# A change to a kernel

A Trainium2 kernel in raw Bass. Each change is traced through the code before it is run; then its result is given, and at the end why.

## The inputs

From the reference program:

~~~python
D_MODEL = 1024
BATCH = 1
SEQ = 512
DEPTH = 1
D_MIX = D_MODEL
A_HEADS = 8
A_HEAD_DIM = 64
A_WIDTH = A_HEADS * A_HEAD_DIM
IDX_HEADS = 8
IDX_DIM = 32
TOPK_MAX = 256
B_HEADS = 8
B_NOPE_DIM = 64
B_ROPE_DIM = 32
B_V_DIM = 64
B_WIDTH = B_HEADS * B_V_DIM
Q_LORA = 256
KV_LORA = 128
ROPE_THETA = 10000.0
Q_BLOCK = 128
DEEPNORM_ALPHA = (2 * DEPTH) ** 0.25
DEEPNORM_BETA = (8 * DEPTH) ** -0.25
LN_EPS = 1e-5
RMS_EPS = 1e-6
IN_SPLITS = (A_WIDTH, A_WIDTH, A_WIDTH, A_WIDTH, IDX_HEADS * IDX_DIM, IDX_DIM, IDX_HEADS,
             Q_LORA, KV_LORA, B_ROPE_DIM, B_WIDTH)
D_IN = sum(IN_SPLITS)
kernel_name = "hymba_dsa_mla_deepnorm_layer"
_drawn_inputs = setup_inputs
def setup_inputs(seed: int = 0) -> dict:
    key = jax.random.key(seed)
    ks = jax.random.split(key, 10)
    x = jax.random.normal(ks[0], (BATCH, SEQ, D_MODEL), jnp.float32)
    positions = jnp.broadcast_to(jnp.arange(SEQ, dtype=jnp.int32), (BATCH, SEQ))
    col_scale = jnp.concatenate([
        jnp.ones((2 * A_WIDTH,), jnp.float32),
        jnp.full((A_WIDTH,), DEEPNORM_BETA, jnp.float32),
        jnp.ones((D_IN - 3 * A_WIDTH,), jnp.float32)])
    w_in = jax.random.normal(ks[1], (DEPTH, D_MODEL, D_IN), jnp.float32) * (D_MODEL ** -0.5) * col_scale
    q_norm_g = 1.0 + 0.01 * jax.random.normal(ks[2], (DEPTH, Q_LORA), jnp.float32)
    w_uq = jax.random.normal(ks[3], (DEPTH, Q_LORA, B_HEADS * (B_NOPE_DIM + B_ROPE_DIM)), jnp.float32) * (Q_LORA ** -0.5)
    kv_norm_g = 1.0 + 0.01 * jax.random.normal(ks[4], (DEPTH, KV_LORA), jnp.float32)
    ukv_scale = jnp.concatenate([jnp.ones((B_NOPE_DIM,), jnp.float32),
                                 jnp.full((B_V_DIM,), DEEPNORM_BETA, jnp.float32)])
    w_ukv = (jax.random.normal(ks[5], (DEPTH, KV_LORA, B_HEADS, B_NOPE_DIM + B_V_DIM), jnp.float32)
             * (KV_LORA ** -0.5) * ukv_scale).reshape(DEPTH, KV_LORA, B_HEADS * (B_NOPE_DIM + B_V_DIM))
    w_out = jax.random.normal(ks[6], (DEPTH, D_MIX, D_MODEL), jnp.float32) * (D_MIX ** -0.5) * DEEPNORM_BETA
    ln_g = 1.0 + 0.01 * jax.random.normal(ks[7], (DEPTH, D_MODEL), jnp.float32)
    ln_b = 0.01 * jax.random.normal(ks[8], (DEPTH, D_MODEL), jnp.float32)
    return {"x": x, "positions": positions, "w_in": w_in, "q_norm_g": q_norm_g,
            "w_uq": w_uq, "kv_norm_g": kv_norm_g, "w_ukv": w_ukv, "w_out": w_out,
            "ln_g": ln_g, "ln_b": ln_b}
def setup_inputs(seed=0):
    import zlib
    import numpy as np
    out = dict(_drawn_inputs(seed))
    spreads = {}
    factors = {'q_norm_g': 8.0, 'w_uq': 3.33, 'kv_norm_g': 8.0, 'ln_g': 5.73, 'ln_b': 5.982}
    for name, (base, spread) in spreads.items():
        noise = np.random.default_rng([zlib.crc32(name.encode()), seed]).standard_normal(out[name].shape)
        drawn = base * np.exp(spread * noise) if base else spread * noise
        out[name] = __import__('jax').numpy.asarray(drawn.astype(out[name].dtype))
    for name, factor in factors.items():
        out[name] = (out[name] * factor).astype(out[name].dtype)
    return out
~~~

## The kernel

This version passes the check below. Parts that the changes do not touch are left out, as marked.

~~~python
import numpy as np
import concourse.bass as bass
from concourse import mybir
from contextlib import ExitStack
P = 128
SEQ, D_MODEL = 512, 1024
TT = SEQ // P
KT = D_MODEL // P
A_HEADS, A_DIM = 8, 64
A_WIDTH = A_HEADS * A_DIM
IDX_HEADS, IDX_DIM = 8, 32
TOP_K = min(256, SEQ // 4)
B_HEADS, NOPE, ROPE_D, V_DIM = 8, 64, 32, 64
B_QK = NOPE + ROPE_D
Q_LORA, KV_LORA = 256, 128
QL_T = Q_LORA // P
ALPHA = 2 ** 0.25
LN_EPS, RMS_EPS = 1e-5, 1e-6
BANK = 512
FREQ_A, FREQ_B = A_DIM // 2, ROPE_D // 2
NEG = -3.0e38
TAKEN = -3.3e38
def build(nc, x, xT, positions, pos_row, freqs, w_in, q_norm_g, w_uq, kv_norm_g, w_ukv, w_out, ln_g, ln_b, out):
    f32, f32r, i32 = mybir.dt.float32, mybir.dt.float32r, mybir.dt.int32
    ACT, ALU = mybir.ActivationFunctionType, mybir.AluOpType
# ... lines 26 to 32 stand in the diff
    w_in_v = w_in.rearrange("(k p) c -> p k c", p=P)
# ... lines 34 to 41 stand in the diff
    SPLIT_LOADS = [q for q in range(KT) if FRONT[2 * q][0] != FRONT[2 * q + 1][0]]
    LOADS = [None if q in SPLIT_LOADS else w_cols(*FRONT[2 * q], FRONT[2 * q][1] + 2) for q in range(KT)]
    LOADS += [w_cols(g, 2 * q, 2 * q + 2) for g in range(G_Q, NG) for q in range(KT // 2)]
    C_UQN = 2 * len(LOADS)
    LOADS.append((w_uq_v[:, :, 0:B_HEADS * NOPE], B_HEADS * NOPE))
    C_UQP = 2 * len(LOADS)
    LOADS.append((w_uq_v[:, :, B_HEADS * NOPE:B_HEADS * B_QK], B_HEADS * ROPE_D))
    C_UKN = 2 * len(LOADS)
    C_UKV = C_UKN + 1
    LOADS.append((w_ukv_v, BANK))
    C_OUT = 2 * len(LOADS)
    LOADS += [(w_out_v[:, k], BANK) for k in range(KT)]
    RING = 8
    RPAIR = RING // 2
    def width(c):
# ... lines 57 to 63 stand in the diff
    NU_A = TT * HEADS
    NU = 2 * NU_A
    NPASS = 2 * TT
    BLOCKS = [(0, 3), (1, 2)]
    A_RANK = [v for block in BLOCKS for v in block]
# ... lines 69 to 99 left out
    PIECES = [[slice(0, BANK), slice(BANK, D_MODEL)]] * (TT - 1) + [[slice(0, BANK), slice(BANK, BANK + BANK // 2),
# ... lines 101 to 105 left out
    x_hi = sb("x_hi", 0, [P, KT, SEQ], f32r)
    x_lo = sb("x_lo", 16, [P, KT, SEQ], f32r)
    qbT = sb("qbT", 0, [B_QK, B_HEADS, SEQ])
    kaT_swap = sb("kaT_swap", 178, [P, A_HEADS, SEQ], f32r)
    w_hi = sb("w_hi", 32, [P, RING, BANK], f32r)
    w_lo = sb("w_lo", 48, [P, RING, BANK], f32r)
    wo_hi = sb("wo_hi", 32, [P, KT, 2, BANK], f32r)
    w_raw = sb("w_raw", 64, [P, RING, BANK])
# ... lines 114 to 126 left out
    tmp = sb("tmp", 94, [P, 2, BANK])
# ... lines 128 to 131 left out
    ik_st = sb("ik_st", 110, [P, TT, 4, IDX_DIM])
# ... lines 133 to 141 left out
    pos_rows = sb("pos_rows", 180, [P, SEQ], i32)
    ang_rows = sb("ang_rows", 182, [P, SEQ])
    turns_rows = sb("turns_rows", 184, [P, SEQ])
# ... lines 145 to 151 left out
    idx_tok = sb("idx_tok", 138, [P, TT, N_IDX])
    lat_tok = sb("lat_tok", 143, [P, TT, N_LAT])
# ... lines 154 to 163 left out
    rope_tmp = sb("rope_tmp", 114, [P, 2, TT, (IDX_HEADS + 1) * IDX_DIM])
# ... lines 165 to 167 left out
    trig = sb("trig", 200.5, [P, 2, TT, FREQ_B])
    ident = sb("ident", 202, [P, P])
    kpe_tok = sb("kpe_tok", 202.5, [P, TT, ROPE_D])
    small = sb("small", 203, [P, 256])
    pos_i = sb("pos_i", 204, [P, TT], i32)
    freq_sb = sb("freq_sb", 204.25, [P, 2 + FREQ_B])
    kpe_blk = sb("kpe_blk", 204.5, [P, TT, ROPE_D])
# ... lines 175 to 185 left out
    iw, half_pi = col(TT * IDX_HEADS), col(1)
    ssq, lat_r = col(2 * TT), col(2 * TT)
# ... lines 188 to 193 left out
    with ExitStack() as ctx:
        ps = ctx.enter_context(nc.psum_tensor("ps", [P, 8, BANK], f32))
        acc, side = ps[:, 0:4], ps[:, 4:8]
# ... lines 197 to 200 left out
        first_loaded, second_loaded = sem("first_loaded"), sem("second_loaded")
        w_loaded = [sem(f"w_loaded{i}") for i in range(RPAIR)]
# ... lines 203 to 207 left out
        kpe_blocked, qpe_blocked = sem("kpe_blocked"), sem("qpe_blocked")
# ... lines 209 to 216 left out
        acc_ready = sem("acc_ready")
        side_ready = sem("side_ready")
        acc_read = [sem(f"acc_read{i}") for i in range(4)]
        side_read = [sem(f"side_read{i}") for i in range(4)]
        trig_arg_ready, trig_ready = sem("trig_arg_ready"), sem("trig_ready")
        idx_rotated, idx_hi_ready = sem("idx_rotated"), sem("idx_hi_ready")
        relu_used = sem("relu_used")
        lat_ms_ready, lat_rs_ready = sem("lat_ms_ready"), sem("lat_rs_ready")
        lat_normed, lat_hi_ready = sem("lat_normed"), sem("lat_hi_ready")
# ... lines 226 to 228 left out
        pos_rows_loaded, q_turned, k_turned = sem("pos_rows_loaded"), sem("q_turned"), sem("k_turned")
        rows_arg_ready, rows_ready = sem("rows_arg_ready"), sem("rows_ready")
# ... lines 231 to 248 left out
        F_IQ = TT
        F_IK = F_IQ + 2
        F_LOGIT = F_IK + 1
        LOGITS = [(m, (h,)) for m in (2, 3) for h in range(IDX_HEADS)] + [(1, (h, h + 4)) for h in range(4)]
        LOGITS_USED = [sum(len(heads) for m, heads in LOGITS[:i + 1]) for i in range(len(LOGITS))]
        F_LAT = F_LOGIT + len(LOGITS)
        F_END = F_LAT + QL_T + 1
        A_QPE = (NG - 1) * TT
        A_QN = A_QPE + TT
        A_KN = A_QN + 4
        A_VB = A_KN + 4
# ... lines 260 to 268 stand in the diff
            if c < N_MIXED - 1:
                eng.wait_ge(chunk_used, c + 1)
            elif c == N_MIXED - 1:
                eng.wait_ge(acc_ready, TT)
            elif c < 2 * KT - 1:
                eng.wait_ge(chunk_used, c)
            elif c == 2 * KT - 1:
                eng.wait_ge(side_ready, TT)
            elif k < KT - 1:
# ... lines 278 to 288 stand in the diff
        def out_ps(i, b):
            bank = (ps_s[:, 0], ps_s[:, 1], ps_o[:, 0])[b] if i == TT - 1 else ps_y[:, b]
            return bank[:, 0:PIECES[i][b].stop - PIECES[i][b].start]
        def held(i, b):
            return out_ps(i, b) if i == TT - 1 and b < 2 else y_of(i)[:, PIECES[i][b]]
        def by_dve(u):
            return u < NU_A and u % 2 == 0
        def wait_copied(eng, u):
            n = sum(by_dve(w) for w in range(u + 1))
            if by_dve(u):
                eng.wait_ge(probsT_copied_dve, n)
            else:
                eng.wait_ge(probsT_copied, u + 1 - n)
        def copy_free(eng, u):
            if u < NU_A:
                if last_user(u) is not None:
                    eng.wait_ge(pv_done, HEADS * (last_user(u) // HEADS + 1))
                return probsT[u][:, :]
            if u >= NU - 2 * HEADS:
                eng.wait_ge(pv_done, HEADS * (u // HEADS - 1))
            elif u >= NU_A + len(probsT_b):
                eng.wait_ge(pv_done, HEADS * ((u - len(probsT_b)) // HEADS + 1))
# ... lines 311 to 321 left out
        def oT_low(eng, i, b):
            dst = (oT0, oT1)[i % 2]
            n = SPLIT_ORDER.index((i, b))
            eng.wait_ge(oT_hi_ready, n + 1)
            if n > 0:
                eng.wait_ge(oT_lo_ready, n)
            eng.tensor_tensor(dst[:, 1, 4 * b:4 * b + 4, :], oT_src(i, b), dst[:, 0, 4 * b:4 * b + 4, :],
# ... lines 329 to 332 left out
            return [(b, k, j) for b, (k0, k1) in blocks for low in (False, True)
                    for k in range(k0, k1) for j in ((2,) if low else (0, 1))]
        @block.sync
        def _(sp):
            def load(q):
# ... lines 338 to 353 stand in the diff
            xT_v = xT.rearrange("(k p) t -> p k t", p=P)
            for q, (a, b) in enumerate(((0, 1), (1, 2), (2, 4), (4, 6), (6, 8))):
                sp.dma_start(x_raw[:, a:b, :], xT_v[:, a:b, :]).then_inc(x_loaded[q], 16)
                if q < RPAIR:
                    load(q)
            sp.dma_start(gq, q_norm_g).then_inc(norm_g_loaded, 16)
            sp.dma_start(gkv, kv_norm_g).then_inc(norm_g_loaded, 16)
            def turn(src, dst, done):
                for r in range(0, P, 2 * FREQ_A):
                    for a in range(2):
                        sp.dma_start(dst[r + FREQ_A * a:r + FREQ_A * (a + 1)],
                                     src[r + FREQ_A * (1 - a):r + FREQ_A * (2 - a)]).then_inc(done, 16)
            for q in range(RPAIR, C_OUT // 2):
                load(q)
                if q == POS_ROWS_AT:
                    sp.dma_start(pos_rows[:, :], pos_row.broadcast_to([P, SEQ])).then_inc(pos_rows_loaded, 16)
                if q == Q_TURN_AT:
                    for b in range(4):
                        wait_tok(sp, G_Q, b)
                    sp.wait_ge(relu_used, (TT - 1) * IDX_HEADS)
                    turn(qT, qT_turned, q_turned)
                if q == K_TURN_AT:
                    for b in range(4):
                        wait_tok(sp, G_K, b)
                    turn(kT, kT_turned, k_turned)
            for h in range(0, A_HEADS, 2):
                sp.wait_ge(k_low_ready, h + 2)
# ... lines 381 to 386 left out
            sp.wait_ge(kpe_blocked, 1)
            sp.wait_ge(q_low_ready, A_HEADS)
            for a in range(P // SQ):
                place(a, kbT[NOPE:B_QK, 0:1, :], kpe_blk, kpe_placed)
            def load_early(k):
                if k >= KT // 2 + 2:
                    sp.wait_ge(wo_hi_ready, 2 * WO_ORDER.index(k - 2) + 2)
                sp.dma_start(wo_early[:, k % 2], w_out_v[:, k]).then_inc(early_loaded[k % 2], 16)
            for k in range(1, KT // 2):
                load(C_OUT // 2 + k)
            sp.wait_ge(acc_ready, A_VB)
            sp.wait_ge(kpe_placed, 16 * P // SQ)
# ... lines 399 to 405 left out
            sp.wait_ge(acc_ready, A_END)
            for k in range(KT // 2 + 1, KT):
                load_early(k)
            sp.wait_ge(scores_ready, NU_A)
            for k in range(KT // 2, KT):
                sp.dma_start(wo_raw_b[:, k - KT // 2], w_out_v[:, k]).then_inc(raw_b_loaded[k - KT // 2], 16)
            sp.dma_start(lng[:, :], ln_g.broadcast_to([P, D_MODEL])).then_inc(ln_loaded, 16)
            sp.dma_start(lnb[:, :], ln_b.broadcast_to([P, D_MODEL])).then_inc(ln_loaded, 16)
            for i in range(2):
                m = ORDER[i]
                sp.dma_start(x_res[:, i, :], x[m * P:(m + 1) * P, :]).then_inc(xres_loaded[i], 16)
            for i, m in enumerate(ORDER):
                for b, cols in enumerate(PIECES[i][0:2]):
                    sp.wait_ge(y_ready, 2 * i + b + 1)
                    sp.dma_start(out[m * P:(m + 1) * P, cols], y_of(i)[:, cols]).then_inc(stored, 16)
                if i + 2 < TT:
                    m2 = ORDER[i + 2]
                    sp.dma_start(x_res[:, i, :], x[m2 * P:(m2 + 1) * P, :]).then_inc(xres_loaded[i], 16)
            sp.wait_ge(stored, 16 * sum(len(pieces) for pieces in PIECES))
        @block.gpsimd
        def _(pool):
            pool.memset(warm[:, :], 0.0).then_inc(warm_ready, 1)
            pool.memset(half_pi, float(np.pi / 2)).then_inc(half_pi_ready, 1)
# ... lines 429 to 436 left out
            def rotate_queries(i):
# ... lines 438 to 442 left out
                pool.tensor_tensor(qT_turned[:, i], qT_turned[:, i], sin_rows[:, :], ALU.mult).then_inc(q_step, 1)
                pool.tensor_tensor(qT[:, i], qT[:, i], cos_rows[:, :], ALU.mult).then_inc(q_step, 1)
                pool.wait_ge(q_step, 2 * (i + 1))
                pool.tensor_tensor(qT[:, i], qT[:, i], qT_turned[:, i], ALU.add).then_inc(q_rotated, 1)
            for c in range(C_OUT):
# ... lines 448 to 453 stand in the diff
                pool.tensor_tensor(w_lo[:, s, 0:n], w_raw[:, s, 0:n], w_hi[:, s, 0:n], ALU.subtract).then_inc(w_lo_ready, 1)
                if c == KT * (G_Q + 1) - 1:
                    pool.wait_ge(const_ready, 5)
                    pool.wait_ge(lat_ms_ready, 1)
                    pool.tensor_tensor(lat_r, lat_r, minus_half, ALU.pow).then_inc(lat_rs_ready, 1)
                if c in Q_ROTATE_AT:
                    rotate_queries(Q_ROTATE_AT.index(c))
                if Q_LOW_AT <= c < Q_LOW_AT + A_HEADS:
                    h = c - Q_LOW_AT
                    pool.wait_ge(q_hi_ready, h + 1)
                    pool.wait_ge(w_lo_ready, c + 1)
# ... lines 465 to 471 stand in the diff
                    pool.wait_ge(qpe_rotated, 2 * m)
                n = B_HEADS * ROPE_D
                src, t1, t2 = (v.rearrange("p (h a f) -> p h a f", a=2, f=FREQ_B)
                               for v in (qpe_tok[:, m, :], tmp[:, 0, 0:n], tmp[:, 1, 0:n]))
                cos, sin = (trig[:, j, m, :].unsqueeze(1).broadcast_to([P, B_HEADS, FREQ_B]) for j in (1, 0))
                for a in range(2):
                    pool.tensor_tensor(t1[:, :, a], src[:, :, a], cos, ALU.mult).then_inc(q_step, 1)
                    pool.tensor_tensor(t2[:, :, a], src[:, :, 1 - a], sin, ALU.mult).then_inc(q_step, 1)
                pool.wait_ge(q_step, 2 * (A_HEADS // 2) + 4 * (m + 1))
                pool.tensor_tensor(src[:, :, 0], t1[:, :, 0], t2[:, :, 0], ALU.subtract).then_inc(qpe_rotated, 1)
                pool.tensor_tensor(src[:, :, 1], t1[:, :, 1], t2[:, :, 1], ALU.add).then_inc(qpe_rotated, 1)
            def scale_gate_a(v):
# ... lines 484 to 486 left out
                g3 = gate[:, m, 0:A_WIDTH].rearrange("p (h d) -> p h d", h=HEADS)
                r = rinv_a[:, HEADS * (A_RANK.index(v) % 2):HEADS * (A_RANK.index(v) % 2 + 1)]
                for h in (slice(0, HEADS // 2), slice(HEADS // 2, HEADS)):
                    ins = pool.tensor_tensor(g3[:, h], g3[:, h], r[:, h].unsqueeze(2).broadcast_to([P, HEADS // 2, A_DIM]), ALU.mult)
                ins.then_inc(gate_a_scaled, 1)
            for i, k in enumerate(WO_ORDER):
# ... lines 493 to 495 left out
                if k < KT // 2:
                    pool.wait_ge(w_loaded[(C_OUT // 2 + k) % RPAIR], loaded(C_OUT + 2 * k))
                else:
                    pool.wait_ge(early_loaded[k % 2], 16 * ((k - KT // 2) // 2 + 1))
                if i == 0:
                    pool.wait_ge(acc_ready, A_VB)
                if k == 2:
                    pool.wait_ge(acc_ready, A_END)
# ... lines 504 to 511 left out
            def wo_low_b(k):
                pool.wait_ge(raw_b_loaded[k - KT // 2], 16)
                pool.wait_ge(wo_hi_ready, 2 * WO_ORDER.index(k) + 2)
                for h in range(2):
                    for cols in HALVES:
                        ins = pool.tensor_tensor(wo_lo(k, h)[:, cols], wo_raw_b[:, k - KT // 2, h, cols], wo_hi[:, k, h, cols],
# ... lines 518 to 555 left out
            cols = PIECES[TT - 1][2]
            pool.wait_ge(last_scaled, 1)
            pool.tensor_tensor(y_last[:, cols], y_last[:, cols], lnb[:, cols], ALU.add).then_inc(last_ready, 1)
        @block.scalar
        def _(act):
            act.dma_start(w_raw[:, 0:1, 0:N_IDX], w_cols(G_IDX, 0, 1)[0]).then_inc(first_loaded, 16)
            act.dma_start(pos_i[:, :], positions).then_inc(pos_loaded, 16)
            act.dma_start(freq_sb[:, :], freqs).then_inc(pos_loaded, 16)
            act.wait_ge(warm_ready, 1)
            act.activation(unused, warm[:, 0:1], ACT.Silu)
            def split_hi(c):
# ... lines 567 to 569 left out
                elif c == 2:
                    act.wait_ge(second_loaded, 16)
                else:
                    act.wait_ge(w_loaded[(c // 2) % RPAIR], loaded(c))
                dst = w_hi[:, s, 0:n]
                if c >= RING:
                    wait_chunk_used(act, c - RING)
                act.activation(dst, w_raw[:, s, 0:n], ACT.Copy).then_inc(w_hi_ready, 1)
            def evac_group(g):
                dst = {G_IDX: idx_tok, G_LAT: lat_tok, G_Q: qT, G_K: kT, G_V: va}.get(g, gate)
                off = A_WIDTH if g == G_GB else 0
                n = GROUPS[g][1]
                if g == G_GA:
                    act.wait_ge(relu_used, (TT - 1) * IDX_HEADS)
                    act.wait_ge(kpe_blocked, 1)
                    act.wait_ge(side_ready, F_LAT + QL_T + 1)
# ... lines 586 to 594 stand in the diff
            for c in range(N_MIXED):
                g, k = FRONT[c]
                if g == G_IDX and k > 0:
                    act.wait_ge(x_loaded[k if k < 2 else 1 + k // 2], 16)
                    act.activation(x_hi[:, k, :], x_raw[:, k, :], ACT.Copy).then_inc(x_hi_ready, 1)
                split_hi(c)
            def idx_high(n):
                act.wait_ge(side_ready, n + 1)
                dst = iq_hi[:, n - F_IQ, :] if n < F_IK else ik_hi[:, :]
                act.activation(dst, side[:, n % 4, 0:SEQ - P if n < F_IK else SEQ], ACT.Copy).then_inc(idx_hi_ready, 1)
            def relu_unit(i):
# ... lines 606 to 610 left out
                act.activation(relu[:, i % 4, 0:N], side[:, n % 4, 0:N], ACT.Relu, scale=IDX_DIM ** -0.5).then_inc(side_read[n % 4], 2)
# ... lines 612 to 618 left out
            def high_parts(src, dst, i, done):
                for a in range(2):
                    rows = slice(A_DIM * a, A_DIM * (a + 1))
                    act.activation(dst[rows, 2 * i + a, :], src[rows, i, :], ACT.Copy).then_inc(done, 1)
# ... lines 623 to 681 left out
            def copy_probsT(u):
                N = unit(u)[3]
                act.wait_ge(transposed, slot_of[u] + 1)
                dst = copy_free(act, u)
# ... lines 686 to 726 left out
            cols = PIECES[TT - 1][2]
# ... lines 728 to 733 left out
        def _(dve):
            count = [0]
            def step(ins):
                ins.then_inc(dve_step, 1)
                count[0] += 1
                return count[0]
            def after(ins):
                dve.wait_ge(dve_step, step(ins))
            V = nc.vector
            def x_low(k):
                dve.wait_ge(x_loaded[k if k < 2 else 1 + k // 2], 16)
                dve.wait_ge(x_hi_ready if k > 0 else x0_hi_ready, max(k, 1))
                V.tensor_tensor(x_lo[:, k, :], x_raw[:, k, :], x_hi[:, k, :], ALU.subtract).then_inc(x_lo_ready, 1)
            dve.wait_ge(x_loaded[0], 16)
            V.tensor_copy(x_hi[:, 0, :], x_raw[:, 0, :]).then_inc(x0_hi_ready, 1)
# ... lines 749 to 751 left out
            ROUND = 1.5 * 2 ** 23
            two_pi = 2 * np.pi
# ... lines 754 to 757 left out
            last = step(V.tensor_tensor(ang.rearrange("p (t f) -> p t f", t=TT), pos_i[:, :].unsqueeze(2).broadcast_to([P, TT, FREQ_B]),
                                        freq_sb[:, 2:].unsqueeze(1).broadcast_to([P, TT, FREQ_B]), ALU.mult))
            x_low(3)
            dve.wait_ge(dve_step, last)
            last = step(V.tensor_scalar(turns, ang, float(1 / two_pi), ROUND, ALU.mult, ALU.add))
            for k in range(4, KT):
                x_low(k)
            dve.wait_ge(dve_step, last)
            def reduce_angle(ang, turns, ready):
                after(V.tensor_scalar(turns, turns, ROUND, None, ALU.subtract))
                for c in (C1, C2, C3):
                    after(V.scalar_tensor_tensor(out=ang, in0=turns, scalar=-c, in1=ang, op0=ALU.mult, op1=ALU.add))
                step(V.scalar_tensor_tensor(out=turns, in0=ang, scalar=-1.0, in1=ang, op0=ALU.mult, op1=ALU.max))
                V.tensor_scalar(ang, ang, 3.1415925, -3.1415925, ALU.min, ALU.max).then_inc(ready, 1)
            reduce_angle(ang, turns, trig_arg_ready)
            def rope(dst, src, tmp_cos, tmp_sin, half, cos, sin):
                def pieces(v):
                    return v.rearrange("p t (g f) -> p t g f", f=half)
                def side_of(v, a):
                    return v.rearrange("p t (h a f) -> p t h a f", a=2, f=half)[:, :, :, a]
                step(V.tensor_tensor(pieces(tmp_cos), pieces(src), cos, ALU.mult))
                last = step(V.tensor_tensor(pieces(tmp_sin), pieces(src), sin, ALU.mult))
# ... lines 780 to 799 stand in the diff
                    src = lat_tok[:, m, a:b]
                    last = step(V.tensor_tensor_reduce(out=tmp[:, m % 2, a:b], in0=src, in1=src, scale=1.0, scalar=0.0,
                                                       op0=ALU.mult, op1=ALU.add, accum_out=ssq[:, 2 * m + j:2 * m + j + 1]))
                dve.wait_ge(dve_step, last)
            ssq2, lat_r2 = (v.rearrange("p (t j) -> p t j", j=2) for v in (ssq, lat_r))
            for j, n in enumerate((Q_LORA, KV_LORA)):
                last = step(V.tensor_scalar(lat_r2[:, :, j], ssq2[:, :, j], 1.0 / n, RMS_EPS, ALU.mult, ALU.add))
            dve.wait_ge(dve_step, last)
            dve.sem_inc(lat_ms_ready, 1)
            for n in range(F_IQ, F_LOGIT):
                hi, lo = (iq_hi[:, n - F_IQ, :], iq_lo[:, n - F_IQ, :]) if n < F_IK else (ik_hi[:, :], ik_lo[:, :])
# ... lines 811 to 824 stand in the diff
                sc = score[:, SCORE_AT[m]:SCORE_AT[m] + N]
                n = F_LOGIT + i
                dve.wait_ge(side_read[n % 4], seen(n) + 2)
                for a, h in enumerate(heads):
                    if h > 0:
                        dve.wait_ge(relu_used, LOGITS_USED[i] - len(heads) + a)
                    V.scalar_tensor_tensor(out=sc, in0=relu[:, i % 4, a * N:(a + 1) * N],
                                           scalar=iw[:, m * IDX_HEADS + h:m * IDX_HEADS + h + 1],
# ... lines 833 to 842 stand in the diff
                    if r > 0:
                        dve.wait_ge(dve_step, count[0] - 2)
                    step(V.max(top8[:, 8 * j:8 * j + 8], sc))
                for j, sc in enumerate(spans):
                    dve.wait_ge(dve_step, count[0] - 2)
                    step(V.match_replace(out=sc, in_to_replace=top8[:, 8 * j:8 * j + 8], in_values=sc, imm_value=TAKEN))
            dve.wait_ge(dve_step, count[0])
            V.tensor_scalar(score[:, :], score[:, :], TAKEN, NEG, ALU.not_equal, ALU.mult).then_inc(bias_ready, 1)
            for t in range(QL_T + 1):
                n = F_LAT + t
                dve.wait_ge(lat_hi_ready, t + 1)
                V.scalar_tensor_tensor(out=latT_lo[:, t, :], in0=side[:, n % 4], scalar=gq[:, t:t + 1] if t < QL_T else gkv,
                                       in1=latT_hi[:, t, :], op0=ALU.mult, op1=ALU.subtract).then_inc(side_read[n % 4], 2)
# ... lines 856 to 859 left out
            for i in range(A_HEADS // 2):
                V.tensor_tensor(kT_turned[:, i], kT_turned[:, i], sin_rows[:, :], ALU.mult).then_inc(k_step, 1)
                V.tensor_tensor(kT[:, i], kT[:, i], cos_rows[:, :], ALU.mult).then_inc(k_step, 1)
            for i in range(A_HEADS // 2):
                dve.wait_ge(k_step, 2 * (i + 1))
                V.tensor_tensor(kT[:, i], kT[:, i], kT_turned[:, i], ALU.add).then_inc(k_rotated, 1)
# ... lines 866 to 868 left out
            def qpe_blocks(m):
                dve.wait_ge(qpe_rotated, 2 * TT)
                V.transpose(qpe_blk[:, :, m, :], qpe_tok[:, m, :].rearrange("p (h d) -> p h d", d=ROPE_D)).then_inc(qpe_blocked, 1)
# ... lines 872 to 884 left out
            for first, dst in ((A_QN, qbT), (A_KN, kbT)):
                for p in range(4):
                    dve.wait_ge(acc_ready, first + p + 1)
# ... lines 888 to 918 left out
            def ln_residual(i, b):
                cols, v = PIECES[i][b], held(i, b)
                src = out_ps(i, b)
# ... lines 922 to 937 left out
            def ln_centre(i, b):
                cols, v = PIECES[i][b], held(i, b)
                if i == 0 and b == 0:
                    dve.wait_ge(ln_loaded, 32)
                ins = V.scalar_tensor_tensor(out=v, in0=v, scalar=aggr[:, 0:1], in1=lng[:, cols], op0=ALU.subtract, op1=ALU.mult)
# ... lines 943 to 946 left out
            def ln_scale(i, b):
                cols, v = PIECES[i][b], y_of(i)
# ... lines 949 to 1008 left out
        def _(pe):
            mm = nc.tensor.matmul
            def products(dst, pairs, start, stop):
                for j, (a, b) in enumerate(pairs):
# ... lines 1013 to 1051 stand in the diff
                            ins.then_inc(side_ready, 1)
                        elif m == TT - 1:
                            ins.then_inc(chunk_used, 1)
            def group(g, beside=None):
                n = GROUPS[g][1]
                for k in range(KT):
                    c = KT * g + k
                    s = c % RING
# ... lines 1060 to 1067 stand in the diff
                            pairs = ((wh, x_hi[:, k, :]), (wl, x_hi[:, k, :]), (wh, x_lo[:, k, :]))
                        else:
                            wh, wl = w_hi[:, s, 0:n], w_lo[:, s, 0:n]
                            pairs = ((x_hi[:, k, t], wh), (x_hi[:, k, t], wl), (x_lo[:, k, t], wh))
                        ins = products(acc[:, m, 0:n], pairs, k == 0, k == KT - 1)
                        if k == KT - 1:
                            ins.then_inc(acc_ready, 1)
                        elif m == TT - 1:
# ... lines 1076 to 1078 left out
            def fill(n):
                if n >= 4:
                    pe.wait_ge(side_read[n % 4], seen(n))
                return side[:, n % 4]
            def idx_transposes(n):
# ... lines 1084 to 1089 stand in the diff
                    tiles = [idx_tok[:, m, quad] for m in range(1, TT)]
                else:
                    tiles = [ik_st[:, m].rearrange("p a d -> p (a d)") for m in range(TT)]
                for j, src in enumerate(tiles):
                    ins = nc.tensor.transpose(bank[:, j * P:(j + 1) * P], src, ident[:, :])
                ins.then_inc(side_ready, 1)
            def idx_logits(i):
                banks = [fill(F_LOGIT + i + b) for b in range(4)]
                m, rounds = LOGITS[i][0], len(LOGITS[i][1])
                N, t = (m + 1) * P, slice((m - 1) * P, m * P)
                if i == 0:
                    for n in range(F_IQ, F_IK + 1):
                        pe.wait_ge(side_read[n % 4], seen(n) + 2)
# ... lines 1103 to 1110 left out
            def lat_transposes():
                pe.wait_ge(lat_normed, 2 * TT)
# ... lines 1113 to 1127 left out
            for _ in range(NWARM):
                mm(side[:, 0, 0:P], warm[:, :], warm[:, :], start=True, stop=True)
# ... lines 1130 to 1133 left out
            def wait_chunk(c):
                pe.wait_ge(w_hi_ready, c + 1)
                pe.wait_ge(w_lo_ready, c + 1)
            for n in range(F_LAT, F_LAT + QL_T + 1):
                pe.wait_ge(side_read[n % 4], seen(n) + 2)
# ... lines 1139 to 1145 stand in the diff
                    ins = products(acc[:, m, 0:npe], ((latT_hi[:, t, t0], w_hi[:, s, 0:npe]), (latT_hi[:, t, t0], w_lo[:, s, 0:npe]),
# ... lines 1147 to 1153 stand in the diff
                                               (w_lo[:, s, cols], latT_hi[:, t, :])), t == 0, t == QL_T - 1)
                ins.then_inc(acc_ready, 1)
            def scores(u):
                v, m, h, N = unit(u)
                b = u % 2
                if u < 2:
                    pe.wait_ge(side_read[b], SIDE_LAST[b])
                else:
                    pe.wait_ge(masked_ready, u - 1)
                t = slice(m * P, (m + 1) * P)
# ... lines 1164 to 1173 left out
                else:
                    if u == NU_A:
                        for p in range(4):
                            pe.wait_ge(acc_read[p], ACC_LAST[p])
                        pe.wait_ge(kpe_copied, 16)
                        pe.wait_ge(qpe_placed, 16 * P // SQ)
                    if v == PARTS_OF:
# ... lines 1181 to 1185 left out
                        ins = products(ps_s[:, b, 0:N], ((q_hi, k_hi), (q_hi, k_lo), (q_lo, k_hi)), True, True)
                    else:
                        ins = mm(ps_s[:, b, 0:N], qbT[:, h, t], kbT[:, h, 0:N], start=True, stop=True)
                ins.then_inc(scores_ready, 1)
            for u in range(2):
# ... lines 1191 to 1204 stand in the diff
                if j == 2:
                    ins.then_inc(acc_ready, 1)
            def slot(n):
                if n < 2:
                    pe.wait_ge(side_read[2 + n], SIDE_LAST[2 + n])
                elif not isinstance(slots[n - 2], int):
# ... lines 1211 to 1221 left out
            def outputs(u):
                v, m, h, N = unit(u)
                if v < TT:
                    if u % HEADS < HEADS - 1:
                        return
                    if u % BLOCK_UNITS == HEADS - 1:
                        for b in range(2):
                            bank = 2 * (u // BLOCK_UNITS) + b
                            pe.wait_ge(acc_read[bank], ACC_LAST[bank])
# ... lines 1231 to 1267 left out
            def out_products(i, a, z):
                last, steps = i == TT - 1, out_steps(i)
                for n in range(a, z):
                    b, k, j = steps[n]
                    first, final = n == steps.index((b, 0, 0)), n == steps.index((b, KT - 1, 2))
                    cols = PIECES[i][b]
# ... lines 1274 to 1322 left out
            out_products(TT - 2, NSTEP // 2, NSTEP)
            out_products(TT - 1, last_first, last_all)
NWARM = 9
LO_LAG = 1
T_LAG, PV_LAG = 3, 5
# ... lines 1328 to 1334 stand in the diff
WO_ORDER = (1, 3, 4, 0, 2, 5, 6, 7)
VB_AT = [2, 2, 2, 4, 4, 6, 6, 8, 10, 14, 16, 18]
TURN_AT = [28, 36, 38, 44]
GATE_AT = [28, 37, 39, 45]
A_T_LAG, A_PV_LAG = 3, 5
# ... lines 1340 to 1378 left out
~~~

## The check

Each version is built for the chip and then run in the instruction-level simulator with its race detector on. The run must end, and the outputs must be finite and agree with the reference within bounds. A version can fail by a data race, a semaphore race, a deadlock, NaN or inf, wrong values, a read of memory that it has not written, or a refusal by the build. The simulator fills memory that was never written with NaN and refuses most reads of bytes that still belong to an earlier tile.

## Change 1, to the kernel above

~~~diff
--- before.py
+++ after.py
@@ -26,7 +26,8 @@
     c0 = 4 * A_WIDTH
     N_IDX = IDX_HEADS * IDX_DIM + IDX_DIM + IDX_HEADS
     N_LAT = Q_LORA + KV_LORA + ROPE_D
-    GROUPS = [(c0, N_IDX), (c0 + N_IDX, N_LAT), (0, BANK), (A_WIDTH, BANK), (2 * A_WIDTH, BANK),
+    N_SHARED = IDX_DIM + IDX_HEADS
+    GROUPS = [(c0, N_IDX), (c0 + N_IDX - N_SHARED, N_SHARED + N_LAT), (0, BANK), (A_WIDTH, BANK), (2 * A_WIDTH, BANK),
               (3 * A_WIDTH, BANK), (c0 + N_IDX + N_LAT, BANK)]
     G_IDX, G_LAT, G_Q, G_K, G_V, G_GA, G_GB = range(7)
     NG = len(GROUPS)
@@ -34,8 +35,9 @@
     w_uq_v = w_uq.rearrange("(k p) c -> p k c", p=P)
     w_ukv_v = w_ukv.rearrange("p (s c) -> p s c", s=2)
     w_out_v = w_out.rearrange("(k p) (s c) -> p k s c", p=P, s=2)
-    FRONT = [(G_IDX, 0), (G_LAT, 0)] + [(G_IDX, k) for k in range(1, KT)] + [(G_LAT, k) for k in range(1, KT)]
-    N_MIXED = KT + 1
+    N_BOTH = 3
+    FRONT = [(g, k) for k in range(N_BOTH) for g in (G_IDX, G_LAT)] + [(g, k) for g in (G_IDX, G_LAT) for k in range(N_BOTH, KT)]
+    N_MIXED = KT + N_BOTH
     def w_cols(g, k0, k1):
         c, n = GROUPS[g]
         return w_in_v[:, k0:k1, c:c + n], n
@@ -57,7 +59,7 @@
         return GROUPS[FRONT[c][0]][1] if c < 2 * KT else LOADS[c // 2][1]
     def loaded(c):
         q = c // 2
-        return 16 * sum((1, 2)[r in SPLIT_LOADS] for r in range(q % RPAIR, q + 1, RPAIR)) - (16 if q % RPAIR == 0 else 0)
+        return 16 * sum(2 if r in SPLIT_LOADS and r >= 2 else 1 for r in range(q % RPAIR, q + 1, RPAIR))
     ACC_GROUP = {g: n for n, g in enumerate((G_IDX, G_Q, G_K, G_V, G_GA, G_GB))}
     ORDER = [3, 2, 1, 0]
     HEADS = A_HEADS
@@ -260,9 +262,11 @@
         A_END = A_VB + TT
         def seen(n):
             return 2 * (n // 4)
+        def acc_seen(n):
+            return seen(n) - (2 if n % 4 == 0 else 0)
         def last_seen(fills, bank):
             return seen([n for n in fills if n % 4 == bank][-1]) + 2
-        ACC_LAST = [last_seen(range(A_END), b) for b in range(4)]
+        ACC_LAST = [last_seen(range(A_END), b) - (2 if b == 0 else 0) for b in range(4)]
         SIDE_LAST = [last_seen(range(F_END), b) for b in range(4)]
         def wait_chunk_used(eng, c):
             g, k = divmod(c, KT)
@@ -278,11 +282,16 @@
                 eng.wait_ge(chunk_used, (KT - 1) * g + k + 1)
             else:
                 eng.wait_ge(acc_ready, TT * (ACC_GROUP[g] + 1))
+        def front_cols(g, m):
+            n = GROUPS[g][1]
+            return slice(N_SHARED if g == G_LAT and m > 0 else 0, n)
+        def front_tiles(g):
+            return range(1 if g == G_IDX else 0, TT)
         def wait_tok(eng, g, m):
             if g == G_LAT:
                 eng.wait_ge(side_read[m], 2)
             else:
-                eng.wait_ge(acc_read[m], 2 * (ACC_GROUP[g] + 1))
+                eng.wait_ge(acc_read[m], acc_seen(TT * ACC_GROUP[g] + m) + 2)
         def low_part(eng, src, dst, h):
             rows, low = slice(A_DIM * (h % 2), A_DIM * (h % 2 + 1)), slice(A_DIM * (1 - h % 2), A_DIM * (2 - h % 2))
             return eng.tensor_tensor(dst[low, h, :], src[rows, h // 2, :], dst[rows, h, :], ALU.subtract)
@@ -338,16 +347,13 @@
                 if q >= RPAIR:
                     sp.wait_ge(w_lo_ready, 2 * (q - RPAIR) + 2)
                 s = 2 * (q % RPAIR)
-                if q == 1:
-                    src, n = LOADS[q]
-                    sp.dma_start(w_raw[:, s:s + 1, 0:n], src[:, 0:1]).then_inc(second_loaded, 16)
-                    sp.dma_start(w_raw[:, s + 1:s + 2, 0:n], src[:, 1:2]).then_inc(w_loaded[q], 16)
-                elif q in SPLIT_LOADS:
+                if q in SPLIT_LOADS:
                     for c in (2 * q, 2 * q + 1):
                         g, k = FRONT[c]
                         src, n = w_cols(g, k, k + 1)
                         if c > 0:
-                            sp.dma_start(w_raw[:, c % RING:c % RING + 1, 0:n], src).then_inc(w_loaded[q % RPAIR], 16)
+                            sp.dma_start(w_raw[:, c % RING:c % RING + 1, 0:n],
+                                         src).then_inc(second_loaded if c == 2 else w_loaded[q % RPAIR], 16)
                 else:
                     src, n = LOADS[q]
                     sp.dma_start(w_raw[:, s:s + 2, 0:n], src).then_inc(w_loaded[q % RPAIR], 16)
@@ -448,6 +454,8 @@
                 n, s = width(c), c % RING
                 if c == 0:
                     pool.wait_ge(first_loaded, 16)
+                elif c == 2:
+                    pool.wait_ge(second_loaded, 16)
                 else:
                     pool.wait_ge(w_loaded[(c // 2) % RPAIR], loaded(c))
                 pool.wait_ge(w_hi_ready, c + 1)
@@ -465,7 +473,7 @@
                     low_part(pool, qT, qaT, h).then_inc(q_low_ready, 1)
                     pool.wait_ge(q_low_ready, h + 1)
             for m in range(TT):
-                pool.wait_ge(acc_read[m], seen(A_QPE) + 2)
+                pool.wait_ge(acc_read[m], acc_seen(A_QPE + m) + 2)
                 if m == 0:
                     pool.wait_ge(lat_hi_ready, QL_T + 1)
                 else:
@@ -586,9 +594,13 @@
                 if g == G_LAT:
                     for m in range(TT):
                         act.wait_ge(side_ready, m + 1)
-                        act.activation(dst[:, m, 0:n], side[:, m, 0:n], ACT.Copy).then_inc(side_read[m], 2)
+                        if m == 0:
+                            act.activation(idx_tok[:, 0, IDX_HEADS * IDX_DIM:N_IDX - IDX_HEADS], side[:, 0, 0:IDX_DIM],
+                                           ACT.Copy).then_inc(side_read[0], 1)
+                        src = side[:, m, front_cols(G_LAT, m).stop - front_cols(G_LAT, m).start - N_LAT:][:, 0:N_LAT]
+                        act.activation(dst[:, m, :], src, ACT.Copy).then_inc(side_read[m], 1 if m == 0 else 2)
                     return
-                for m in range(TT):
+                for m in range(1 if g == G_IDX else 0, TT):
                     act.wait_ge(acc_ready, TT * ACC_GROUP[g] + m + 1)
                     act.activation(dst[:, m, off:off + n], acc[:, m, 0:n],
                                    ACT.Silu if g in (G_GA, G_GB) else ACT.Copy).then_inc(acc_read[m], 2)
@@ -780,20 +792,28 @@
                 dve.wait_ge(dve_step, last)
                 step(V.tensor_tensor(side_of(dst, 0), side_of(tmp_cos, 0), side_of(tmp_sin, 1), ALU.subtract))
                 after(V.tensor_tensor(side_of(dst, 1), side_of(tmp_cos, 1), side_of(tmp_sin, 0), ALU.add))
-            def trig_of(n):
-                return (trig[:, j].unsqueeze(2).broadcast_to([P, TT, n, FREQ_B]) for j in (1, 0))
+            def trig_of(n, a=0, z=TT):
+                return (trig[:, j, a:z].unsqueeze(2).broadcast_to([P, z - a, n, FREQ_B]) for j in (1, 0))
             nrot = (IDX_HEADS + 1) * IDX_DIM
             dve.wait_ge(trig_ready, 1)
-            for m in range(TT):
+            for m in range(1, TT):
                 wait_tok(dve, G_IDX, m)
             for k in range(2):
                 dve.wait_ge((x_hi_ready, x_lo_ready)[k], (KT - 1, KT)[k])
-            step(V.tensor_scalar(iw.rearrange("p (t h) -> p t h", t=TT), idx_tok[:, :, nrot:N_IDX],
+            step(V.tensor_scalar(iw.rearrange("p (t h) -> p t h", t=TT)[:, 1:TT], idx_tok[:, 1:TT, nrot:N_IDX],
                                  IDX_HEADS ** -0.5, None, ALU.mult))
-            rot = idx_tok[:, :, 0:nrot]
-            rope(rot, rot, rope_tmp[:, 0], rope_tmp[:, 1], FREQ_B, *trig_of(2 * (IDX_HEADS + 1)))
-            k4 = idx_tok[:, :, IDX_HEADS * IDX_DIM:nrot].unsqueeze(2).broadcast_to([P, TT, 4, IDX_DIM])
-            V.tensor_copy(ik_st[:, :, :, :], k4).then_inc(idx_rotated, 1)
+            def rotate_index(a, z, c):
+                rot = idx_tok[:, a:z, c:nrot]
+                rope(rot, rot, rope_tmp[:, 0, a:z, c:], rope_tmp[:, 1, a:z, c:], FREQ_B, *trig_of((nrot - c) // FREQ_B, a, z))
+                k4 = idx_tok[:, a:z, IDX_HEADS * IDX_DIM:nrot].unsqueeze(2).broadcast_to([P, z - a, 4, IDX_DIM])
+                V.tensor_copy(ik_st[:, a:z], k4).then_inc(idx_rotated, 1)
+            rotate_index(1, TT, 0)
+            dve.wait_ge(pos_rows_loaded, 16)
+            after(V.tensor_tensor(ang_rows[:, :], pos_rows[:, :], freq_sb[:, 0:1].broadcast_to([P, SEQ]), ALU.mult))
+            after(V.tensor_scalar(turns_rows[:, :], ang_rows[:, :], float(1 / two_pi), ROUND, ALU.mult, ALU.add))
+            reduce_angle(ang_rows[:, :], turns_rows[:, :], rows_arg_ready)
+            dve.wait_ge(side_read[0], 1)
+            rotate_index(0, 1, IDX_HEADS * IDX_DIM)
             for m in range(TT):
                 wait_tok(dve, G_LAT, m)
                 for j, (a, b) in enumerate(((0, Q_LORA), (Q_LORA, Q_LORA + KV_LORA))):
@@ -811,14 +831,17 @@
                 dve.wait_ge(idx_hi_ready, n - F_IQ + 1)
                 V.tensor_tensor(lo, side[:, n % 4, 0:SEQ - P if n < F_IK else SEQ], hi, ALU.subtract).then_inc(side_read[n % 4], 2)
             dve.wait_ge(lat_rs_ready, 1)
-            for m in range(TT):
+            def normalise_latent(m):
                 for j, (a, b) in enumerate(((0, Q_LORA), (Q_LORA, Q_LORA + KV_LORA))):
-                    last = V.tensor_scalar(lat_tok[:, m, a:b], lat_tok[:, m, a:b], lat_r[:, 2 * m + j:2 * m + j + 1],
-                                           None, ALU.mult).then_inc(lat_normed, 1)
-            rope(kpe_tok[:, :, :], lat_tok[:, :, Q_LORA + KV_LORA:N_LAT], rope_tmp[:, 0, :, 0:ROPE_D], rope_tmp[:, 1, :, 0:ROPE_D],
-                 FREQ_B, *trig_of(2))
-            V.transpose(kpe_blk[:, :, :].rearrange("p m t -> p (m t)"),
-                        kpe_tok[:, :, :].rearrange("p m d -> p (m d)")).then_inc(kpe_blocked, 1)
+                    V.tensor_scalar(lat_tok[:, m, a:b], lat_tok[:, m, a:b], lat_r[:, 2 * m + j:2 * m + j + 1],
+                                    None, ALU.mult).then_inc(lat_normed, 1)
+            def rotate_shared_key():
+                products_of = (tmp[:, j, 0:TT * ROPE_D].rearrange("p (t d) -> p t d", t=TT) for j in range(2))
+                rope(kpe_tok[:, :, :], lat_tok[:, :, Q_LORA + KV_LORA:N_LAT], *products_of, FREQ_B, *trig_of(2))
+                V.transpose(kpe_blk[:, :, :].rearrange("p m t -> p (m t)"),
+                            kpe_tok[:, :, :].rearrange("p m d -> p (m d)")).then_inc(kpe_blocked, 1)
+            for m in range(2):
+                normalise_latent(m)
             dve.wait_ge(const_ready, 5)
             for i, (m, heads) in enumerate(LOGITS):
                 N = (m + 1) * P
@@ -833,10 +856,9 @@
                                            in1=causal[:, SEQ - N:SEQ] if h == 0 else sc, op0=ALU.mult,
                                            op1=ALU.add).then_inc(relu_used, 1)
             dve.wait_ge(relu_used, (TT - 1) * IDX_HEADS)
-            dve.wait_ge(pos_rows_loaded, 16)
-            after(V.tensor_tensor(ang_rows[:, :], pos_rows[:, :], freq_sb[:, 0:1].broadcast_to([P, SEQ]), ALU.mult))
-            after(V.tensor_scalar(turns_rows[:, :], ang_rows[:, :], float(1 / two_pi), ROUND, ALU.mult, ALU.add))
-            reduce_angle(ang_rows[:, :], turns_rows[:, :], rows_arg_ready)
+            for m in range(2, TT):
+                normalise_latent(m)
+            rotate_shared_key()
             spans = [score[:, SCORE_AT[m]:SCORE_AT[m] + (m + 1) * P] for m in range(1, TT)]
             for r in range(TOP_K // 8):
                 for j, sc in enumerate(spans):
@@ -1013,39 +1035,38 @@
                     ins = mm(dst, a, b, start=start and j == 0, stop=stop and j == len(pairs) - 1)
                 return ins
             def front_bank(g, m):
-                return (acc if g == G_IDX else side)[:, m, 0:GROUPS[g][1]]
+                cols = front_cols(g, m)
+                return (acc if g == G_IDX else side)[:, m, 0:cols.stop - cols.start]
             def mixed_chunks():
                 for step in range(N_MIXED + LO_LAG):
                     if step < N_MIXED:
                         g, k = FRONT[step]
                         pe.wait_ge(x_hi_ready if k > 0 else x0_hi_ready, max(k, 1))
                         pe.wait_ge(w_hi_ready, step + 1)
-                        for m in range(TT):
-                            mm(front_bank(g, m), x_hi[:, k, m * P:(m + 1) * P], w_hi[:, step % RING, 0:GROUPS[g][1]],
+                        for m in front_tiles(g):
+                            mm(front_bank(g, m), x_hi[:, k, m * P:(m + 1) * P], w_hi[:, step % RING, front_cols(g, m)],
                                start=k == 0, stop=False)
                     c = step - LO_LAG
                     if c >= 0:
                         (g, k), s = FRONT[c], c % RING
-                        n = GROUPS[g][1]
                         pe.wait_ge(x_lo_ready, k + 1)
                         pe.wait_ge(w_lo_ready, c + 1)
-                        for m in range(TT):
-                            t = slice(m * P, (m + 1) * P)
-                            ins = products(front_bank(g, m), ((x_hi[:, k, t], w_lo[:, s, 0:n]), (x_lo[:, k, t], w_hi[:, s, 0:n])),
+                        for m in front_tiles(g):
+                            t, cols = slice(m * P, (m + 1) * P), front_cols(g, m)
+                            ins = products(front_bank(g, m), ((x_hi[:, k, t], w_lo[:, s, cols]), (x_lo[:, k, t], w_hi[:, s, cols])),
                                            False, g == G_IDX and k == KT - 1)
                             if c == N_MIXED - 1:
-                                ins.then_inc(acc_ready, 1)
+                                ins.then_inc(acc_ready, 2 if m == 1 else 1)
                         if c < N_MIXED - 1:
                             ins.then_inc(chunk_used, 1)
             def latent_chunks():
-                n = GROUPS[G_LAT][1]
                 for c in range(N_MIXED, 2 * KT):
                     k, s = FRONT[c][1], c % RING
                     pe.wait_ge(w_hi_ready, c + 1)
                     pe.wait_ge(w_lo_ready, c + 1)
                     for m in range(TT):
-                        t = slice(m * P, (m + 1) * P)
-                        wh, wl = w_hi[:, s, 0:n], w_lo[:, s, 0:n]
+                        t, cols = slice(m * P, (m + 1) * P), front_cols(G_LAT, m)
+                        wh, wl = w_hi[:, s, cols], w_lo[:, s, cols]
                         ins = products(front_bank(G_LAT, m), ((x_hi[:, k, t], wh), (x_hi[:, k, t], wl), (x_lo[:, k, t], wh)),
                                        False, k == KT - 1)
                         if k == KT - 1:
@@ -1060,8 +1081,8 @@
                     pe.wait_ge(w_hi_ready, c + 1)
                     pe.wait_ge(w_lo_ready, c + 1)
                     for m in range(TT):
-                        if k == 0:
-                            pe.wait_ge(acc_read[m], 2 * ACC_GROUP[g])
+                        if k == 0 and acc_seen(TT * ACC_GROUP[g] + m) > 0:
+                            pe.wait_ge(acc_read[m], acc_seen(TT * ACC_GROUP[g] + m))
                         t = slice(m * P, (m + 1) * P)
                         if g in (G_Q, G_K, G_GB):
                             wh, wl = w_hi[:, s, t], w_lo[:, s, t]
@@ -1084,6 +1105,8 @@
                 if n == F_IQ:
                     pe.wait_ge(idx_rotated, 1)
                     pe.wait_ge(const_ready, 5)
+                elif n == F_IK:
+                    pe.wait_ge(idx_rotated, 2)
                 bank = fill(n)
                 if n < F_IK:
                     quad = slice((n - F_IQ) * P, (n - F_IQ + 1) * P)
@@ -1139,7 +1162,7 @@
             npe = B_HEADS * ROPE_D
             wait_chunk(C_UQP + 1)
             for m in range(TT):
-                pe.wait_ge(acc_read[m], seen(A_QPE + m))
+                pe.wait_ge(acc_read[m], acc_seen(A_QPE + m))
                 t0 = slice(m * P, (m + 1) * P)
                 for t in range(QL_T):
                     s = (C_UQP + t) % RING
@@ -1147,7 +1170,7 @@
                                                       (latT_lo[:, t, t0], w_hi[:, s, 0:npe])), t == 0, t == QL_T - 1)
                 ins.then_inc(acc_ready, 1)
             for p in range(4):
-                pe.wait_ge(acc_read[p], seen(A_QN + p))
+                pe.wait_ge(acc_read[p], acc_seen(A_QN + p))
                 for t in range(QL_T):
                     s, cols = (C_UQN + t) % RING, slice(p * P, (p + 1) * P)
                     ins = products(acc[:, p], ((w_hi[:, s, cols], latT_hi[:, t, :]), (w_hi[:, s, cols], latT_lo[:, t, :]),
@@ -1191,14 +1214,14 @@
                 scores(u)
             wait_chunk(C_UKV)
             for p in range(4):
-                pe.wait_ge(acc_read[p], seen(A_KN + p))
+                pe.wait_ge(acc_read[p], acc_seen(A_KN + p))
                 s, cols = C_UKN % RING, slice(p * P, (p + 1) * P)
                 products(acc[:, p], ((w_hi[:, s, cols], latT_hi[:, QL_T, :]), (w_hi[:, s, cols], latT_lo[:, QL_T, :]),
                                      (w_lo[:, s, cols], latT_hi[:, QL_T, :])), True, True).then_inc(acc_ready, 1)
             def values_b(n):
                 m, j = divmod(n, 3)
                 if j == 0:
-                    pe.wait_ge(acc_read[m], seen(A_VB + m))
+                    pe.wait_ge(acc_read[m], acc_seen(A_VB + m))
                 s, t0 = C_UKV % RING, slice(m * P, (m + 1) * P)
                 lat, w = ((latT_hi, w_hi), (latT_hi, w_lo), (latT_lo, w_hi))[j]
                 ins = mm(acc[:, m], lat[:, QL_T, t0], w[:, s, :], start=j == 0, stop=j == 2)
@@ -1328,7 +1351,7 @@
 NORM_LAG = 2
 NPROBS = 4
 OT_AT = 4
-POS_ROWS_AT, Q_TURN_AT, K_TURN_AT = 12, 19, 23
+POS_ROWS_AT, Q_TURN_AT, K_TURN_AT = 6, 19, 23
 ROWS_AT, Q_HIGH_AT, K_HIGH_AT = 2, 3, 2
 Q_LOW_AT = 45
 PET_AT = [12, 12, 12, 12]
~~~

### Trace

1. The hunks in order.
- `GROUPS`: the latent group starts 40 columns earlier and is 456 wide (`N_SHARED` = 32 + 8).
- `FRONT`, `N_MIXED`: the mixed order now has 11 chunks.
- `loaded`: new counts for `w_loaded`.
- `acc_seen`, `ACC_LAST`: bank 0 of `acc` counts two fewer.
- `front_cols`, `front_tiles`, `wait_tok`: per-tile column ranges, and G_IDX skips tile 0.
- SP `load`: split loads, with `second_loaded` for chunk 2.
- Pool: a `second_loaded` wait, and `acc_seen` before the query rope.
- ACT evacuation: tile 0 of the latent bank is read in two pieces.
- DVE: `rotate_index` runs twice, the row angles move ahead of the logits, half of the latent normalisation and the shared-key rope move behind them, and the rope scratch becomes `tmp`.
- PE: `mixed_chunks`, `latent_chunks`, waits through `acc_seen`, and `idx_rotated` 2.
- `POS_ROWS_AT` goes from 12 to 6.

2. Load order. `FRONT` is I0 L0 I1 L1 I2 L2 I3 I4 I5 I6 I7 L3 L4 L5 L6 L7. Pairs of unequal group are q = 0, 1, 2, 5. The unsplit pairs are q=3 (I3,I4), q=4 (I5,I6), q=6 (L4,L5) and q=7 (L6,L7), each consecutive in k, so `w_cols(*FRONT[2 * q], FRONT[2 * q][1] + 2)` names the right rows.

3. Does `loaded` match the increments?
- Slot 0: chunk 1 gives 16 (chunk 0 goes to `first_loaded`), and q=4 brings 32. The formula gives 16 and 32.
- Slot 1: chunk 3 gives 16 (chunk 2 goes to `second_loaded`), and q=5 adds two DMAs, 48. The formula gives 16 and 48.
- Slot 2: q=2 gives 32, q=6 gives 48. Slot 3: q=3 gives 16.

Two DMAs share a semaphore at q=2 and q=5, and the Trainium skill's DMA page warns that partial counts say nothing. Both chunks wait for the full total, so that closes. Pool's chunk 2 now waits `second_loaded`, as ACT does.

4. Chunk counters. `chunk_used` rises for c = 0..9 in the mixed part (10), then for c = 11..14 (14). `wait_chunk_used` asks c+1 below 10, `acc_ready` 4 at c=10, `chunk_used` c for 11..14, and `side_ready` 4 at 15. At c=11 the count is 11, at c=14 it is 14. The next group asks 7*2+k+1 = 15 upward. These agree. At c=10 the tiles are m = 1, 2, 3 with increments 2, 1, 1, so `acc_ready` reaches 2, 3, 4, and ACT waits m+1 = 2, 3, 4. Good.

5. x parts. ACT makes `x_hi[k]` at each G_IDX chunk with k>0: c=2, 4, 6..10, seven in all. L1 and L2 follow I1 and I2, so `x_hi_ready` ≥ k has its producer. PE's low step at c=10 waits `x_lo_ready` 8, hence `latent_chunks` (k=3..7) needs no x wait.

6. PSUM. Tile 0 of G_IDX no longer touches `acc` bank 0. The `side` banks each hold one group, opened by `start=k == 0` at chunk 1 and closed at k=7, with the same columns each time (0:456 for m=0, 0:416 otherwise). Both widths are below 512. No second group opens in those banks in between.

7. Bank 0 accounting. For G_Q m=0, `acc_seen(4)` = 2-2 = 0, so there is no wait; it is the bank's first writer. m=1: 2, matching the G_IDX evacuation. G_K m=0: 4-2 = 2, the G_Q evacuation. A_QPE=24: 12-2 = 10 = five evacuations (Q, K, V, GA, GB). A_QN=28: 12. `ACC_LAST[0]` is also two lower. Every printed wait on `acc_read` that used `seen` is changed; waits in left-out lines cannot be checked.

8. Tile 0 columns. The weight range starts at c0+256, so `side[:, 0, 0:32]` is the index key and 32:40 is the head weights. The copy goes to `idx_tok[:, 0, 256:288]`. The latent source for m=0 starts at 456-416 = 40, and for m>0 at 416-416 = 0. Both take 416 columns. Increments on `side_read[0]` are 1 + 1 = 2, so `seen` stays true. The DVE wait at 1 can only be met by the first ACT copy, since the queue is strict FIFO.

9. Are the unwritten bytes of tile 0 read? `idx_tok[:, 0, 0:256]` and 288:296 are never written. `iw` is computed for 1:TT, query transposes use `range(1, TT)`, and the logits have m in 1, 2, 3. `rotate_index(0, 1, 256)` touches only 256:288. Nothing reads the holes.

10. Shapes. `rotate_index(1, 4, 0)`: 288/16 = 18 pieces, trig `[P, 3, 18, 16]`. `rotate_index(0, 1, 256)`: 2 pieces, trig `[P, 1, 2, 16]`, and scratch `rope_tmp[:, j, 0:1, 256:]` is 32 wide and disjoint from the first call. `ik_st[:, a:z]` is `[P, z-a, 4, 32]`, as is `k4`. The shared-key scratch is 128 columns of `tmp`, viewed `[P, 4, 32]`. All operands are SBUF on DVE.

11. Does PE read the rotated key too early? Fills 4 and 5 need tiles 1..3, covered by `idx_rotated` 1. Fill 6 reads all tiles and waits for 2.

12. Deadlock? The second rotation needs `pos_rows` and `side_read[0]` ≥ 1. SP sends `pos_rows` after load 6, which waits `w_lo_ready` 6. The latent evacuation needs chunks 11..15, which need ACT, Pool and PE but not the later DVE work. `fill(4)` already waits `side_read[0]` ≥ 2, so the transposes cannot precede the latent chunks. Pool's chunk-23 wait on `lat_ms_ready` needs DVE past the same points. No cycle in the printed lines.

13. Latent order. `lat_normed` reaches 8 only after the logits; `lat_transposes` owns fills F_LAT and later, behind the logit fills. The DVE logits wait on nothing of the transposes. The shared-key rope reads columns 384:416, which normalisation does not alter, and `wait_tok` ordered them after ACT.

14. Does `tmp` collide with Pool's query rope? Pool waits `lat_hi_ready` 3, which no longer implies the shared-key rope is done. It also waits `acc_read[m]` ≥ 12 for m=0, which includes the G_GA evacuation, and ACT waits `kpe_blocked` 1 before that one. `kpe_blocked` is incremented by the transpose after the rope's `after(...)`. Ordered.

15. Aliases. Offsets 180 to 186 KiB are now written before the logits end, and `tmp` (94 to 98 KiB) after them. `kaT_swap` (178 to 194) is a product of the later rotated keys. `qT_turned`, the relu ring, `x_raw` and `sin_rows` have left-out addresses, so an overlap cannot be shown. `rope_tmp` is released before the logits, the reason for the move to `tmp` being plausible but unseen. ACT's row trigonometry formerly inherited the end of the logits through `rows_arg_ready`; whether its destinations need that is also left out.

16. Top-k steps. `relu_used` 24 is still waited before the spans. The rope counts its steps through `step` and `after`, so the `count[0] - 2` waits keep their meaning.

17. Weighing. No printed line yields a fault. The riskiest new access is the shared-key rope's write to `tmp`, closed by `act.wait_ge(kpe_blocked, 1)` ahead of the G_GA evacuation, which Pool's `acc_read` wait includes. What remains is a possible race through a left-out address. The forecast is a pass.

Verdict before the run: it passes the check (chance of passing: 78 in 100).

### Result

The version passed the check. It also gave the right result on a Trainium2 chip.

## Why change 1 passed

A near version read memory that it had not written, or went out of bounds:

~~~text
RuntimeError: Attempt to read data for sbuf tensor qT_79 (id: 36) accessed memory that's potentially conflicting with
  - rope_tmp_131 (line 107, 
~~~

From that version to this one:

~~~diff
--- before.py
+++ after.py
@@ -837,6 +837,6 @@
                                     None, ALU.mult).then_inc(lat_normed, 1)
             def rotate_shared_key():
-                rope(kpe_tok[:, :, :], lat_tok[:, :, Q_LORA + KV_LORA:N_LAT], rope_tmp[:, 0, :, 0:ROPE_D],
-                     rope_tmp[:, 1, :, 0:ROPE_D], FREQ_B, *trig_of(2))
+                products_of = (tmp[:, j, 0:TT * ROPE_D].rearrange("p (t d) -> p t d", t=TT) for j in range(2))
+                rope(kpe_tok[:, :, :], lat_tok[:, :, Q_LORA + KV_LORA:N_LAT], *products_of, FREQ_B, *trig_of(2))
                 V.transpose(kpe_blk[:, :, :].rearrange("p m t -> p (m t)"),
                             kpe_tok[:, :, :].rearrange("p m d -> p (m d)")).then_inc(kpe_blocked, 1)
~~~

The easiest place to break is the scratch of the shared-key rotation. The change moves it from before the index logits to after `dve.wait_ge(relu_used, (TT - 1) * IDX_HEADS)`. `rope_tmp` starts at 114 KiB and is 9 KiB per partition. The near version still wrote its products there at that late point. Its message names the pair: a read of `qT` conflicts with `rope_tmp`, so the two share bytes and `qT` no longer held those bytes alone. The offset of `qT` is left out; that ACT had evacuated G_Q before the rope wrote is likely.

In the kernel before the change the rope ran ahead of the logits. Which wait then held back the evacuation of G_Q is not printed.

The passing version writes `tmp[:, j, 0:TT * ROPE_D]`, at 94 to 98 KiB, away from 114 to 123. Pool's query rope also writes `tmp`. Its `acc_read` wait, 12 for tile 0, needs the G_GA evacuation, which follows `act.wait_ge(kpe_blocked, 1)`, and the transpose that increments `kpe_blocked` comes after the rope.

The deciding rule, one tile's bytes must not be overwritten while another tile there is still read, comes from the message. That the near version would give wrong values on a chip is not run.

The trace in hindsight. The forecast was right. Step 14 decided it: five evacuations give 10 on `acc_read[0]`, the query part makes 12, and G_GA among them waits for `kpe_blocked`. Recounting `loaded`, `chunk_used`, `acc_seen` and the shapes confirms the trace's numbers. Step 15 rested on left-out addresses, and called the reason for leaving `rope_tmp` "plausible but unseen"; the message now supplies it, an overlap with `qT`. The open doubts about the earlier row angles and the destinations of ACT's row trigonometry are settled by the pass in the simulator and the right result on the chip, for this schedule.

To carry over. When a computation moves later, check its scratch buffer for tiles at the same addresses that come alive in between, then check the other users of any replacement scratch for a wait that covers the move.
